# A change to a kernel

A Trainium2 kernel in Tile. Each change is traced through the code before it is run; then its result is given, and at the end why.

## The inputs

From the reference program:

~~~python
D_MODEL = 2048
BATCH = 1
SEQ = 512
DEPTH = 1
HEAD_DIM = 128
D_MIX = D_MODEL
A_HEADS = (D_MIX // 2) // HEAD_DIM
A_KV_HEADS = 2
A_WINDOW = 128
A_BLOCK = 128
B_HEADS = (D_MIX // 2) // HEAD_DIM
DILATED_PATTERNS = ((128, 1), (512, 4), (2048, 16))
B_BLOCK = 64
ROT_DIM = HEAD_DIM // 4
ROPE_THETA = 500000.0
D_FF = 4 * D_MODEL
PLE_DIM = 256
ALPHA = (2.0 * DEPTH) ** 0.25
BETA = (8.0 * DEPTH) ** -0.25
LN_EPS = 1e-5
RMS_EPS = 1e-6
NEG_INF = -1e30
A_Q = A_HEADS * HEAD_DIM
A_KV = A_KV_HEADS * HEAD_DIM
B_QKV = B_HEADS * HEAD_DIM
D_IN = A_Q + 2 * A_KV + 3 * B_QKV
kernel_name = "hybrid_window_gqa_dilated_attn_deepnorm"
_first_inputs = setup_inputs
_narrow_inputs = setup_inputs
~~~

The reference program's inputs, by name, type and shape:

~~~text
x: float32 [1, 512, 2048]
p: float32 [1, 1, 512, 256]
positions: int32 [1, 512]
w_in: float32 [1, 2048, 4608]
sink_a: float32 [1, 8]
gn_a: float32 [1, 1024]
gn_b: float32 [1, 1024]
w_o: float32 [1, 2048, 2048]
ln1_g: float32 [1, 2048]
ln1_b: float32 [1, 2048]
w1: float32 [1, 2048, 8192]
w2: float32 [1, 8192, 2048]
w_ple: float32 [1, 256, 2048]
w_ple_gate: float32 [1, 2048, 2048]
ln2_g: float32 [1, 2048]
ln2_b: float32 [1, 2048]
~~~

## The kernel

This version passes the check below.

~~~python
import math
from contextlib import ExitStack
import numpy as np
import concourse.bass as bass
import concourse.tile as tile
from concourse import mybir
from concourse.masks import make_identity
from concourse._compat import with_exitstack
F32 = mybir.dt.float32
R32 = mybir.dt.float32r
I32 = mybir.dt.int32
AF = mybir.ActivationFunctionType
ALU = mybir.AluOpType
P = 128
S = 512
D = 2048
NT = D // P
HD = 128
NQ = S // P
FF = 8192
FC = 1024
NFC = FF // FC
PLE = 256
ALPHA = 2.0 ** 0.25
LN_EPS = 1e-5
RMS_EPS = 1e-6
NEG = -1e30
SCALE = HD ** -0.5
THETA = 500000.0
PAT = ((128, 1), (512, 4), (2048, 16))
WIN = 128
@with_exitstack
def block_kernel(ctx: ExitStack, tc: tile.TileContext, xT, xn, pT, positions, w_in, w_o, w_gate, w_ple,
                 w1, w2, vecs, lnb, sink, mask_a, mask_b, rot, out):
    nc = tc.nc
    const = ctx.enter_context(tc.tile_pool(name="const", bufs=1))
    st = ctx.enter_context(tc.tile_pool(name="st", bufs=4))
    dr = ctx.enter_context(tc.tile_pool(name="dr", bufs=1, space=bass.MemoryType.DRAM))
    wp = ctx.enter_context(tc.tile_pool(name="wp", bufs=1))
    xpc = tc.tile_pool(name="xp", bufs=1)
    xp = xpc.__enter__()
    p1 = tc.tile_pool(name="p1", bufs=1, side="right")
    ph1 = p1.__enter__()
    pool = {"x": (xp, 32), "q": (ph1, 12), "ss": (ph1, 2)}
    pus = tc.tile_pool(name="pu", bufs=4, space=bass.MemoryType.PSUM)
    pss = tc.tile_pool(name="ps", bufs=4, space=bass.MemoryType.PSUM, side="right")
    ps = {"u": pus.__enter__(), "s": pss.__enter__()}
    def t_f(name, tag, dt=F32, rows=P):
        pl, n = pool[tag]
        return pl.tile([rows, S], dt, name=name, tag=tag, bufs=n)
    def w_tile(name, tag, shape=(P, 1024), dt=F32):
        return wp.tile(list(shape), dt, name=name, tag=tag, bufs=WB[tag])
    def pair(name, tag="c"):
        return w_tile(name, tag, (P, 2, S))
    def block(name, tag="g"):
        return w_tile(name, tag, (P, 4, HS))
    def bank(name="u", bufs=4):
        return ps[name].tile([P, S], F32, name=name, tag=name, bufs=bufs)
    def split(src, name, tag):
        hi = t_f(name + "h", tag, R32)
        lo = t_f(name + "l", tag, R32)
        nc.scalar.activation(hi, src, AF.Copy)
        nc.vector.tensor_tensor(lo, src, hi.bitcast(F32), op=ALU.subtract)
        return hi, lo
    def w_load(src, tag):
        t = w_tile("w" + tag, tag)[:, :src.shape[1]]
        (nc.gpsimd if tag == "k" else nc.sync).dma_start(t, src)
        return t
    def w_split(t):
        n = t.shape[1]
        hi = w_tile("wh", "wh", dt=R32)[:, :n]
        lo = w_tile("wl", "wl", dt=R32)[:, :n]
        nc.scalar.activation(hi, t, AF.Copy)
        nc.vector.tensor_tensor(lo, t, hi.bitcast(F32), op=ALU.subtract)
        return hi, lo
    def mm3(o, w, a, start, stop):
        wh, wl = w
        ah, al = a
        nc.tensor.matmul(o, wh, ah, start=start, stop=False)
        nc.tensor.matmul(o, wh, al, start=False, stop=False)
        nc.tensor.matmul(o, wl, ah, start=False, stop=stop)
    def piece_mm(o, raw, acts, k0):
        wh, wl = w_split(raw)
        for j in range(raw.shape[1] // P):
            k = k0 + j
            c = slice(j * P, (j + 1) * P)
            mm3(o, (wh[:, c], wl[:, c]), acts[k], k == 0, k == NT - 1)
    def unit(src, acts, mid=None):
        o = bank()
        for g in range(2):
            piece_mm(o, w_load(src[:, g * 1024:(g + 1) * 1024], "r"), acts, 8 * g)
            if g == 0 and mid:
                mid()
        return o
    def group(srcs, acts, n, then):
        os = [bank() for _ in srcs]
        for g in range(0, NT, 4 * n):
            for u, (o, src) in enumerate(zip(os, srcs)):
                raw = w_load(src[:, g * P:(g + 4 * n) * P], "r")
                then(g, u)
                piece_mm(o, raw, acts, g)
        return os
    y_d = dr.tile([NT, P, S], F32, name="y_d")
    h_d = dr.tile([2, 4, P, 4, HS], F32, name="h_d")
    ple_d = dr.tile([2, 4, P, 2, S], F32, name="ple_d")
    z_d = dr.tile([2, 4, P, 2, S], F32, name="z_d")
    s_d = dr.tile([NFC, 7, P, 4, HS], F32, name="s_d")
    ident = const.tile([P, P], F32, name="ident")
    make_identity(nc, ident)
    ones = const.tile([P, 1], F32, name="ones")
    nc.vector.memset(ones, 1.0)
    vec = const.tile([P, 3, NT], F32, name="vec")
    nsink = const.tile([P, 8], F32, name="nsink")
    snk = const.tile([P, 8], F32, name="snk")
    ma = w_tile("ma", "q")[:, :640]
    mb = w_tile("mb", "q")[:, :896]
    x_hl = [None] * NT
    x_at = {(0, 0): range(4), (0, 1): (4,), (0, 2): (5,), (0, 3): (6, 7)}
    x_at.update({(4, u): (8 + 2 * u, 9 + 2 * u) for u in range(4)})
    def load_x(g, u):
        for k in x_at.get((g, u), ()):
            r = t_f("xr", "q")
            nc.sync.dma_start(r, xT[k])
            x_hl[k] = split(r, "x", "x")
    os0 = group([w_in[u] for u in range(4)], x_hl, 1, load_x)
    nc.gpsimd.dma_start(vec, vecs)
    nc.gpsimd.dma_start(snk, bass.AP(tensor=sink.tensor, offset=sink.offset, ap=[[0, P], [1, 8]]))
    nc.sync.dma_start(ma, mask_a)
    nc.sync.dma_start(mb, mask_b)
    nc.vector.tensor_scalar(nsink, snk, -1.0, None, op0=ALU.mult)
    cosr = ph1.tile([32, S], F32, name="cosr")
    sinr = ph1.tile([32, S], F32, name="sinr")
    rc = const.tile([32, 2], F32, name="rc")
    nc.gpsimd.dma_start(rc, rot)
    pi = t_f("pi", "q", I32, 32)
    nc.gpsimd.dma_start(pi, bass.AP(tensor=positions.tensor, offset=positions.offset, ap=[[0, 32], [1, S]]))
    ang = t_f("ang", "q", F32, 32)
    nc.vector.tensor_copy(ang, pi)
    nc.vector.tensor_scalar(ang, ang, rc[:, 0:1], None, op0=ALU.mult)
    qi = t_f("qi", "q", I32, 32)
    qf = t_f("qf", "q", F32, 32)
    nc.vector.tensor_scalar(qi, ang, 1.0 / (2 * math.pi), None, op0=ALU.mult)
    nc.vector.tensor_copy(qf, qi)
    for c in PI2:
        nc.vector.scalar_tensor_tensor(ang, qf, -c, ang, op0=ALU.mult, op1=ALU.add)
    for lim, op in ((math.pi, ALU.is_gt), (-math.pi, ALU.is_lt)):
        nc.vector.tensor_scalar(qf, ang, lim, None, op0=op)
        for c in PI2:
            s = -c if lim > 0 else c
            nc.vector.scalar_tensor_tensor(ang, qf, s, ang, op0=ALU.mult, op1=ALU.add)
    nc.vector.tensor_scalar(ang, ang, PI_LO, -PI_LO, op0=ALU.min, op1=ALU.max)
    nc.scalar.activation(sinr, ang, AF.Sin)
    nc.vector.tensor_scalar(qf, ang, -1.0, None, op0=ALU.mult)
    nc.vector.tensor_tensor(qf, qf, ang, op=ALU.max)
    nc.vector.tensor_scalar(qf, qf, -1.0, math.pi / 2, op0=ALU.mult, op1=ALU.add)
    nc.scalar.activation(cosr, qf, AF.Sin)
    nc.vector.tensor_scalar(sinr, sinr, rc[:, 1:2], None, op0=ALU.mult)
    swap = [(i + 16) % 32 for i in range(32)]
    def rope_split(o):
        raw = t_f("qr", "q")
        nc.scalar.activation(raw, o, AF.Copy)
        sw = t_f("sw", "q", F32, 32)
        nc.vector.stream_shuffle(sw, raw[:32], swap)
        nc.vector.tensor_tensor(sw, sw, sinr, op=ALU.mult)
        nc.vector.tensor_tensor(raw[:32], raw[:32], cosr, op=ALU.mult)
        nc.vector.tensor_tensor(raw[:32], raw[:32], sw, op=ALU.add)
        return split(raw, "q", "q")
    def v_copy(o):
        raw = t_f("vr", "q")
        nc.scalar.activation(raw, o, AF.Copy)
        return raw
    def v_split(raw):
        pt = bank("s")
        for i in range(NQ):
            nc.tensor.transpose(pt[:, i * P:(i + 1) * P], raw[:, i * P:(i + 1) * P], ident)
        return split(pt, "v", "q")
    SPAN = {True: [(0, NQ)] * NQ, False: [(0, 2), (0, 3), (1, 3), (2, 2)]}
    KEYS = {True: [(b, 0, NQ) for b in range(NQ)],
            False: [(0, 0, 2), (3, 2, 4), (1, 0, 3), (2, 1, 4)]}
    class Head:
        def __init__(self, h, wide):
            self.h, self.wide = h, wide
            self.mask = mb if wide else ma
        def scores(self, q, k):
            wide = self.wide
            mx = st.tile([P, NQ], F32, name="mx")
            self.e = []
            for i, (k0, nk) in enumerate(SPAN[wide]):
                o = bank("s")[:, :nk * P]
                qs = slice(i * P, (i + 1) * P)
                kr = slice(k0 * P, (k0 + nk) * P)
                mm3(o, (q[0][:, qs], q[1][:, qs]), (k[0][:, kr], k[1][:, kr]), True, True)
                if i % 2 == 0:
                    es = pair("e")
                e = es[:, i % 2, :nk * P]
                off = (384 if wide else 256) + (k0 - i) * P
                nc.vector.tensor_tensor_reduce(e, o, self.mask[:, off:off + nk * P], 1.0, -3e38,
                                               op0=ALU.add, op1=ALU.max, accum_out=mx[:, i:i + 1])
                self.e.append(e)
            nm = st.tile([P, NQ], F32, name="nm")
            if wide:
                nc.vector.tensor_scalar(nm, mx, -SCALE, None, op0=ALU.mult)
            else:
                h = self.h
                nc.vector.tensor_scalar(nm, mx, -SCALE, nsink[:, h:h + 1], op0=ALU.mult, op1=ALU.min)
                sk = st.tile([P, NQ], F32, name="sk")
                nc.scalar.activation(sk, nm, AF.Exp, bias=snk[:, h:h + 1])
            den = st.tile([P, NQ], F32, name="den")
            rd = st.tile([P, NQ], F32, name="rd")
            for i, e in enumerate(self.e):
                nc.scalar.activation(e, e, AF.Exp, bias=nm[:, i:i + 1], scale=SCALE, accum_out=den[:, i:i + 1])
            if not wide:
                nc.vector.tensor_tensor(den, den, sk, op=ALU.add)
            nc.vector.reciprocal(rd, den)
            for i, e in enumerate(self.e):
                nc.vector.tensor_scalar(e, e, rd[:, i:i + 1], None, op0=ALU.mult)
        def turn(self):
            self.p = ph, pl = ph1.tile([P, NQ, S], R32, name="ph"), ph1.tile([P, NQ, S], R32, name="pl")
            for i, (k0, nk) in enumerate(SPAN[self.wide]):
                pt = bank("s").rearrange("p (a b) -> p a b", b=P)[:, :nk]
                for j in range(nk):
                    nc.tensor.transpose(pt[:, j], self.e[i][:, j * P:(j + 1) * P], ident)
                c = slice(i * P, (i + 1) * P)
                nc.scalar.activation(ph[:, k0:k0 + nk, c], pt, AF.Copy)
                nc.vector.tensor_tensor(pl[:, k0:k0 + nk, c], pt, ph[:, k0:k0 + nk, c].bitcast(F32),
                                        op=ALU.subtract)
        def values(self, v, ss, os):
            ph, pl = self.p
            o = bank("s")
            keys = KEYS[self.wide]
            for n, (b, q0, q1) in enumerate(keys):
                c = slice(q0 * P, q1 * P)
                r = slice(b * P, (b + 1) * P)
                mm3(o[:, c], (v[0][:, r], v[1][:, r]), (ph[:, b, c], pl[:, b, c]), n == 0, n == NQ - 1)
            if self.h % 2 == 0:
                os.append(pair("o", "k" if self.wide else "g"))
            ot = os[-1][:, self.h % 2]
            nc.scalar.activation(ot, o, AF.Copy)
            if ss is None:
                ss = t_f("ss", "ss")
                nc.scalar.activation(ss, o, AF.Square)
            else:
                sq = t_f("sq", "q")
                nc.scalar.activation(sq, o, AF.Square)
                nc.vector.tensor_tensor(ss, ss, sq, op=ALU.add)
            return ss
    def col_sums(o, src, i0):
        for i in range(NQ):
            nc.tensor.matmul(o[:, i0 + i:i0 + i + 1], src[:, i * P:(i + 1) * P], ones,
                             start=True, stop=True)
    def rsqrt(r, v):
        n = list(v.shape)
        a = st.tile(n, I32, name="ra")
        nc.vector.tensor_scalar(a, v.bitcast(I32), 1, None, op0=ALU.arith_shift_right)
        nc.vector.tensor_scalar(r.bitcast(I32), a, -1.0, float(0x5F3759DF), op0=ALU.mult, op1=ALU.add)
        t = st.tile(n, F32, name="rt")
        for _ in range(3):
            nc.vector.tensor_tensor(t, r, r, op=ALU.mult)
            nc.vector.scalar_tensor_tensor(t, t, -0.5, v, op0=ALU.mult, op1=ALU.mult)
            nc.vector.scalar_tensor_tensor(r, t, 1.5, r, op0=ALU.add, op1=ALU.mult)
    def spread(o, cols):
        for i in range(NQ):
            nc.tensor.matmul(o[:, i * P:(i + 1) * P], cols[:, i:i + 1].to_broadcast([P, P]), ident,
                             start=True, stop=True)
    def rms_stats(ss):
        so = bank("s")
        col_sums(so, ss, 0)
        v = st.tile([P, NQ], F32, name="v")
        nc.vector.tensor_scalar(v, so[:, :NQ], 1.0 / 1024, RMS_EPS, op0=ALU.mult, op1=ALU.add)
        r = st.tile([P, NQ], F32, name="r")
        rsqrt(r, v)
        return r
    def rms_scale(os, r, g0):
        ro = bank("s")
        spread(ro, r)
        rb = t_f("rb", "ss")
        nc.scalar.activation(rb, ro, AF.Copy)
        for j, o in enumerate(os):
            for i in range(2):
                g = g0 + 2 * j + i
                nc.vector.scalar_tensor_tensor(o[:, i], o[:, i], vec[:, 0, g:g + 1], rb, op0=ALU.mult, op1=ALU.mult)
            k = g0 + 2 * j
            nc.sync.dma_start(y_d[k:k + 2].rearrange("k p s -> p k s"), o)
    oA, oB = [], []
    ssA = ssB = None
    kA = [rope_split(os0[0]), rope_split(os0[2])]
    rA = [v_copy(os0[1]), v_copy(os0[3])]
    vA = []
    H, Q = [], []
    def early(h):
        if h == 0:
            vA.extend(v_split(r) for r in rA)
        if h >= 2:
            H[h - 2].turn()
        if 1 <= h <= 8:
            H.append(Head(h - 1, False))
            H[-1].scores(Q[h - 1], kA[(h - 1) // 4])
    def late(h):
        nonlocal ssA
        ssA = H[h].values(vA[h // 4], ssA, oA)
    for h in range(8):
        o = unit(w_in[4 + h], x_hl, lambda: early(h))
        Q.append(rope_split(o))
        if h >= 2:
            late(h - 2)
    V = None
    for h in range(8):
        w = w_in[12 + 3 * h:15 + 3 * h]
        hd = Head(h, True)
        def k_mid():
            nonlocal V
            if h == 0:
                early(8)
            else:
                V = v_split(V)
        def q_mid():
            nonlocal rA
            if h == 0:
                early(9)
            if h == 1:
                rA = rms_stats(ssA)
        k = rope_split(unit(w[0], x_hl, k_mid))
        if h == 0:
            late(6)
        else:
            last.turn()
        q = rope_split(unit(w[1], x_hl, q_mid))
        if h == 0:
            late(7)
        else:
            ssB = last.values(V, ssB, oB)
        o = unit(w[2], x_hl, (lambda: hd.scores(q, k)) if h < 7 else None)
        V = v_copy(o)
        last = hd
        if h == 1:
            rms_scale(oA, rA, 0)
    xpc.__exit__(None, None, None)
    sac = tc.tile_pool(name="sa", bufs=2)
    sa = sac.__enter__()
    hd.scores(q, k)
    g_d = dr.tile([2, 4, P, 2, S], F32, name="g_d")
    def embed(g, p, bank, tag):
        wh, wl = w_split(w_load(w_ple[g], "r"))
        for th in range(2):
            e = pair("pe", tag)
            for i in range(2):
                o = bank()
                t = 2 * th + i
                c = slice(t * P, (t + 1) * P)
                for k in range(2):
                    d = slice(k * S, (k + 1) * S)
                    mm3(o, (p[k][0][:, c], p[k][1][:, c]), (wh[:, d], wl[:, d]), k == 0, k == 1)
                nc.scalar.activation(e[:, i], o, AF.Copy)
            nc.scalar.dma_start(ple_d[th, g], e)
    p_hl = []
    for k in range(2):
        r = t_f("pr", "q")
        nc.sync.dma_start(r, pT[k])
        p_hl.append(split(r, "p", "q"))
    def s_tile(name, tag, shape=(P, 4, HS), dt=F32):
        pl = sa if tag[1] in "1567" else sb
        return pl.tile(list(shape), dt, name=name, tag=tag, bufs=2)
    def put(sg, p, src, key=None):
        hi, lo = (s_tile(f"s{p}{c}", f"s{p}{c}", dt=R32) for c in "hl")
        nc.scalar.activation(hi, src, AF.Copy)
        nc.vector.tensor_tensor(lo, src, hi.bitcast(F32), op=ALU.subtract)
        sg[key or p] = hi, lo
    sy = [{}, {}]
    def y_block(g, i):
        x = block("qh")
        k0 = 8 * (i % 2) + 4 * g
        c = slice((i // 2) * HS, (i // 2 + 1) * HS)
        nc.sync.dma_start(x, y_d[k0:k0 + 4, :, c].rearrange("k p t -> p k t"))
        return x
    def plain(nh, kh, o, steps=range(4)):
        for k in steps:
            wh, wl = w_split(w_load(w_o[0, 2 * kh + nh, k], "r"))
            for j in range(2):
                i = 2 * (k % 2) + j
                c = slice(j * S, (j + 1) * S)
                for t in range(NQ):
                    ah, al = sy[k // 2][((1, 2), (21, 4))[t // 2][kh]]
                    x = slice((t % 2) * P, (t % 2 + 1) * P)
                    first, end = kh == k == j == 0, kh == j == 1 and k == 3
                    nc.tensor.matmul(o[t], ah[:, i, x], wh[:, c], start=first, stop=False)
                    nc.tensor.matmul(o[t], al[:, i, x], wh[:, c], start=False, stop=False)
                    nc.tensor.matmul(o[t], ah[:, i, x], wl[:, c], start=False, stop=end)
    zs = {}
    def x_load(th, n, z):
        nc.scalar.dma_start(z, xn[th * HS:(th + 1) * HS, n * S:(n + 1) * S].rearrange("(t p) s -> p t s", p=P))
    def plain_out(nh, o):
        for th in range(2):
            zs[th, nh] = z = pair("xt", "g")
            x_load(th, nh, z)
            for i in range(2):
                nc.vector.scalar_tensor_tensor(z[:, i], z[:, i], ALPHA, o[2 * th + i], op0=ALU.mult, op1=ALU.add)
            take_stats(th, nh, z)
    bs = [st.tile([P, 4, nc.vector.BN_STATS_DIM], F32, name=f"bs{t}", bufs=1) for t in range(NQ)]
    def take_stats(th, n, z):
        for i in range(2):
            nc.vector.bn_stats(bs[2 * th + i][:, n], z[:, i])
    def row_stats(th):
        mv = st.tile([P, 2, nc.vector.BN_AGGR_DIM], F32, name="mv")
        for i in range(2):
            nc.vector.bn_aggr(mv[:, i], bs[2 * th + i])
        v = st.tile([P, 2], F32, name="v2")
        nc.vector.tensor_scalar(v, mv[:, :, 1], LN_EPS, None, op0=ALU.add)
        r = st.tile([P, 2], F32, name="r2")
        rsqrt(r, v)
        return mv, r
    for g in range(2):
        put(sy[g], 1, y_block(g, 0))
        put(sy[g], 7, y_block(g, 2), 21)
    embed(0, p_hl, bank, "g")
    V = v_split(V)
    embed(1, p_hl, bank, "g")
    hd.turn()
    o = [bank() for _ in range(NQ)]
    plain(0, 0, o, range(2))
    ssB = hd.values(V, ssB, oB)
    plain(0, 0, o, range(2, 3))
    rB = rms_stats(ssB)
    plain(0, 0, o, range(3, 4))
    rms_scale(oB, rB, 8)
    p1.__exit__(None, None, None)
    pss.__exit__(None, None, None)
    sbc = tc.tile_pool(name="sb", bufs=2, side="right")
    sb = sbc.__enter__()
    ps["c"] = ps["pt"] = ctx.enter_context(tc.tile_pool(name="pc", bufs=1, space=bass.MemoryType.PSUM, side="right"))
    for g in range(2):
        put(sy[g], 2, y_block(g, 1))
        put(sy[g], 4, y_block(g, 3))
    def y_sums(g):
        x = y_block(g, 3)
        nc.vector.tensor_tensor(x, x, y_block(g, 2), op=ALU.add)
        put(sy[g], 5, x)
        nc.vector.tensor_tensor(x, x, y_block(g, 0), op=ALU.subtract)
        put(sy[g], 6, x)
        y = y_block(g, 1)
        nc.vector.tensor_tensor(y, y, x, op=ALU.subtract)
        put(sy[g], 3, y)
    plain(0, 1, o, range(2))
    y_sums(0)
    plain(0, 1, o, range(2, 4))
    y_sums(1)
    plain_out(0, o)
    pus.__exit__(None, None, None)
    ps["a"] = ps["b"] = ctx.enter_context(tc.tile_pool(name="pa", bufs=1, space=bass.MemoryType.PSUM))
    def chain(c):
        return ps[c].tile([P, 2, S], F32, name=c, tag=c, bufs=1)
    def pt_bank(shape=(P, S)):
        return ps["pt"].tile(list(shape), F32, name="pt", tag="pt", bufs=2)
    o = chain("c")
    o = [o[:, 0], o[:, 1], pt_bank(), pt_bank()]
    plain(1, 0, o)
    for g in range(2):
        x, y = y_block(g, 0), y_block(g, 2)
        nc.vector.tensor_tensor(x, x, y, op=ALU.subtract)
        put(sy[g], 7, x)
    plain(1, 1, o)
    plain_out(1, o)
    def factors(g, sg):
        q = {}
        def get(*ks):
            for i in ks:
                q[i] = block("qh")
                nc.sync.dma_start(q[i], h_d[g, i])
        def b2():
            get(0, 2)
            nc.vector.tensor_tensor(q[2], q[0], q[2], op=ALU.subtract)
            put(sg, 7, q[2])
        def b3():
            get(1, 3)
            nc.vector.tensor_tensor(q[1], q[1], q[3], op=ALU.subtract)
            nc.vector.tensor_tensor(q[1], q[1], q[2], op=ALU.add)
            put(sg, 3, q[1])
        return [b2, b3, lambda: put(sg, 4, q[3])]
    def f_factors(m, sg):
        at = {False: {}, True: {}}
        for p in range(1, 8):
            for g in range(2):
                def step(p=p, g=g):
                    x = block("qs", "q")
                    nc.sync.dma_start(x, s_d[2 * m + g, p - 1])
                    put(sg[g], p, x)
                late = p in LATE
                at[late].setdefault(LATE[p][g] if late else STEPS.index((p, 2 * g + 1)) + 2, []).append(step)
        return at
    def strassen(src, sg, read, hold=False, between={}, steps=None):
        bank = {c: chain(c) for c in "abc"}
        b11, b12, b21, b22, t1, t2, t3, t4 = ({} for _ in range(8))
        def get(b, k, q, tag):
            if k not in b:
                b[k] = w_load(src(k, q), tag)
            return b[k]
        def sum4(k):
            if k not in t4:
                t4[k] = t2[k]
                nc.vector.tensor_tensor(t4[k], get(b21, k, 2, "r"), t2[k], op=ALU.subtract)
            return t4[k]
        def sum3(k, b):
            x = b12[k] if hold else w_load(src(k, 1), "q")
            nc.vector.tensor_tensor(x, b, x, op=ALU.subtract)
            t3[k] = x
            return x
        def factor(p, k):
            if p == 1:
                return get(b11, k, 0, "r")
            if p == 5:
                spent = k in b11
                x, y = get(b11, k, 0, "r"), get(b12, k, 1, "g" if hold else "q")
                get(t2, k, 3, "k")
                t1[k] = x if spent else y
                nc.vector.tensor_tensor(t1[k], y, x, op=ALU.subtract)
                nc.vector.tensor_tensor(t2[k], t2[k], t1[k], op=ALU.subtract)
                return t1[k]
            if p == 6:
                return t2[k]
            if p == 3:
                x = w_load(src(k, 3), "r")
                if k not in t3:
                    sum3(k, x)
                return x
            if p == 7:
                return t3[k] if k in t3 else sum3(k, w_load(src(k, 3), "r"))
            if p == 2:
                return get(b21, k, 2, "r")
            return sum4(k)
        for n, (p, k) in enumerate(steps or STEPS):
            for f in between.get(n, ()):
                f()
            ch, first = CHAIN[p]
            wh, wl = w_split(factor(p, k))
            if p == 6 and k in b21:
                sum4(k)
            sh, sl = sg[k // 2][p]
            skip = not first
            for j in range(2):
                i = 2 * (k % 2) + j
                c = slice(j * S, (j + 1) * S)
                for t in range(2):
                    x = slice(t * P, (t + 1) * P)
                    o = bank[ch][:, t]
                    nc.tensor.matmul(o, sh[:, i, x], wh[:, c], start=first and k == 0 and j == 0, stop=False,
                                     skip_group_check=skip)
                    nc.tensor.matmul(o, sl[:, i, x], wh[:, c], start=False, stop=False, skip_group_check=skip)
                    nc.tensor.matmul(o, sh[:, i, x], wl[:, c], start=False, stop=k == 3 and j == 1,
                                     skip_group_check=skip)
            if k == 3:
                read(p, bank[ch])
    def quarters(done, tags={}):
        c = {}
        def read(p, b):
            q = READ[p]
            if p in (1, 5, 6, 4):
                c[q] = pair(f"c{q[0]}{q[1]}", tags.get(q, "c"))
                nc.scalar.activation(c[q], b, AF.Copy)
            else:
                nc.vector.tensor_tensor(c[q], c[q], b, op=ALU.add)
            if p in LAST:
                done(*q, c[q])
        return read
    sh = [{}, {}]
    ha = {}
    def turned(th, n):
        z, g = zs[th, n], n % 2
        nc.gpsimd.dma_start(z_d[th, n], z)
        i = 2 * th + n // 2
        ha[g, i] = x = s_tile("ha", {0: "s4h", 1: "s4l", 2: "s7h", 3: "s7l"}[i])
        for b0 in (0, 2):
            pt = pt_bank((P, 2, HS))
            for b in range(2):
                for t in range(2):
                    nc.tensor.transpose(pt[:, b, t * P:(t + 1) * P], z[:, t, (b0 + b) * P:(b0 + b + 1) * P], ident)
            for b in range(2):
                j = 4 * n + b0 + b
                nc.scalar.activation(x[:, b0 + b], pt[:, b], AF.Identity, bias=vec[:, 2, j:j + 1],
                                     scale=vec[:, 1, j:j + 1])
        nc.gpsimd.dma_start(h_d[g, i], x)
    def norm_rows(th):
        mv, r = row_stats(th)
        for n in (0, 2, 1, 3):
            for i in range(2):
                z = zs[th, n][:, i]
                nc.vector.tensor_scalar(z, z, mv[:, i, 0:1], r[:, i:i + 1], op0=ALU.subtract, op1=ALU.mult)
            turned(th, n)
            g = n % 2
            if th == 1 and n >= 2:
                x = ha[g, 3]
                nc.vector.tensor_tensor(x, x, ha[g, 2], op=ALU.add)
                put(sh[g], 5, x)
            if th == 0 and n < 2:
                put(sh[g], 1, ha[g, 0])
                x = ha[g, 3]
                nc.vector.tensor_tensor(x, x, ha[g, 0], op=ALU.subtract)
                put(sh[g], 6, x)
            if th == 0 and n >= 2:
                put(sh[g], 2, ha[g, 1])
    def mixed(th, nh, y):
        n = 2 + nh
        z = s_tile("xt", "s1h", (P, 2, S))
        x_load(th, n, z)
        zs[th, n] = y
        nc.vector.scalar_tensor_tensor(y, z, ALPHA, y, op0=ALU.mult, op1=ALU.add)
        take_stats(th, n, y)
        if (th, 5 - n) in zs:
            norm_rows(th)
            if th == 1:
                ph, pl = (s_tile(f"p{c}", "s1l", (P, 2, S), R32) for c in "hl")
                r = pair("pr", "q")
                nc.sync.dma_start(r, pT.rearrange("k p s -> p k s"))
                nc.scalar.activation(ph, r, AF.Copy)
                nc.vector.tensor_tensor(pl, r, ph.bitcast(F32), op=ALU.subtract)
                rest.append([(ph[:, k], pl[:, k]) for k in range(2)])
    rest = []
    strassen(lambda k, q: w_o[1, q, k], sy, quarters(mixed, {(1, 0): "k"}), steps=ENDS)
    for g in range(2, 4):
        embed(g, rest[0], pt_bank, "q")
    steps = [factors(g, sh[g]) for g in range(2)]
    mid = {3 + 2 * n: [f] for n, f in enumerate(steps[0] + steps[1])}
    for c in range(2):
        def gated(th, nh, g, c=c):
            nc.scalar.activation(g, g, AF.Sigmoid)
            nc.scalar.dma_start(g_d[th, 2 * c + nh], g)
        strassen(lambda k, q, c=c: w_gate[c, q, k], sh, quarters(gated), between=mid if c == 0 else {},
                 steps=FIRST5 if c == 0 else None)
    def residual(th, n):
        t = {}
        def load():
            for name, d in (("zn", z_d), ("sg", g_d), ("pl", ple_d)):
                t[name] = pair(name, "g")
                nc.sync.dma_start(t[name], d[th, n])
            t["gb"] = pair("gb", "g")
            nc.sync.dma_start(t["gb"], bass.AP(tensor=lnb.tensor, offset=lnb.offset + n * S,
                                               ap=[[0, P], [D, 2], [1, S]]))
        def scaled():
            nc.vector.tensor_tensor(t["sg"], t["sg"], t["pl"], op=ALU.mult)
            for i in range(2):
                z = t["zn"][:, i]
                nc.vector.scalar_tensor_tensor(z, z, ALPHA, t["gb"][:, 0], op0=ALU.mult, op1=ALU.mult)
        def summed():
            for i in range(2):
                z = t["zn"][:, i]
                nc.vector.scalar_tensor_tensor(z, t["gb"][:, 1], ALPHA, z, op0=ALU.mult, op1=ALU.add)
            nc.vector.tensor_tensor(t["zn"], t["zn"], t["sg"], op=ALU.add)
            nc.gpsimd.dma_start(z_d[th, n], t["zn"])
        return load, scaled, summed
    sf = [{}, {}]
    at = f_factors(0, sf)
    for n in range(NFC):
        f = {}
        mid = dict(at[False]) if n == NFC - 1 else {}
        for i, step in zip((6, 10, 13), residual(n % 2, n // 2)):
            mid[i] = mid.get(i, []) + [step]
        def squared(th, nh, x, n=n, f=f):
            f[th, nh] = y = block("f")
            for i in range(2):
                pt = pt_bank((P, 4, P))
                for b in range(4):
                    nc.tensor.transpose(pt[:, b], x[:, i, b * P:(b + 1) * P], ident)
                nc.scalar.activation(y[:, :, i * P:(i + 1) * P], pt, AF.Relu)
            nc.scalar.activation(y, y, AF.Square)
            def keep(p, t, eng=nc.gpsimd):
                eng.dma_start(s_d[n, p - 1], t)
            if (th, nh) != (1, 0):
                keep({(0, 0): 1, (0, 1): 2, (1, 1): 4}[th, nh], y, nc.scalar)
            else:
                nc.vector.tensor_tensor(f[1, 1], f[1, 0], f[1, 1], op=ALU.add)
                keep(5, f[1, 1])
            if (th, nh) == (0, 0):
                nc.vector.tensor_tensor(f[1, 0], f[0, 0], f[1, 0], op=ALU.subtract)
                keep(7, f[1, 0])
                nc.vector.tensor_tensor(f[1, 1], f[1, 1], f[0, 0], op=ALU.subtract)
                keep(6, f[1, 1])
                nc.vector.tensor_tensor(f[0, 1], f[0, 1], f[1, 1], op=ALU.subtract)
                keep(3, f[0, 1])
        strassen(lambda k, q, n=n: w1[n, q, k], sh, quarters(squared), between=mid)
    gb = []
    def last_sum(c):
        z, ends = {}, []
        for q in ((0, 0), (1, 1), (0, 1), (1, 0)):
            z[q] = x = pair("zl", "q" if q == (1, 0) else "c")
            nc.sync.dma_start(x, z_d[q[0], 2 * c + q[1]])
        def read(p, b):
            q = READ[p]
            nc.vector.tensor_tensor(z[q], z[q], b, op=ALU.add)
            if p in LAST:
                for t in range(2):
                    nc.vector.bn_stats(bs[2 * q[0] + t][:, 2 * c + q[1]], z[q][:, t])
                if c == 0:
                    nc.gpsimd.dma_start(z_d[q[0], q[1]], z[q])
            if p in LAST:
                ends.append(q[0])
                if c == 1 and ends.count(q[0]) == 2:
                    finish(q[0], z)
            if c == 1 and p == 5:
                for n in range(2):
                    gb.append([])
                    for i in range(2):
                        x = s_tile("gb", ("s5h", "s5l")[i], (P, 1024))
                        off = lnb.offset + (2 + i) * D + n * 1024
                        nc.gpsimd.dma_start(x, bass.AP(tensor=lnb.tensor, offset=off, ap=[[0, P], [1, 1024]]))
                        gb[n].append(x)
        return read
    def finish(th, z):
        mv, r = row_stats(th)
        for i in range(2):
            t = 2 * th + i
            x = s_tile("zf", ("s1h", "s1l")[th], (P, 2, S))
            nc.sync.dma_start(x, z_d[th, 0:2, :, i].rearrange("n p s -> p n s"))
            rows = slice(t * P, (t + 1) * P)
            for y, n, k in ((x.rearrange("p n s -> p (n s)"), 0, 2), (z[th, 0][:, i], 2, 1), (z[th, 1][:, i], 3, 1)):
                c = slice(n * S, (n + k) * S)
                g, b = gb[n // 2]
                o = slice((n % 2) * S, (n % 2 + k) * S)
                nc.vector.scalar_tensor_tensor(y, y, mv[:, i, 0:1], g[:, o], op0=ALU.subtract, op1=ALU.mult)
                nc.vector.scalar_tensor_tensor(y, y, r[:, i:i + 1], b[:, o], op0=ALU.mult, op1=ALU.add)
                nc.sync.dma_start(out[rows, c], y)
    NM = NFC // 2
    for m in range(NM):
        more = m < NM - 1
        late = at[True]
        if more:
            nsf = [{}, {}]
            at = f_factors(m + 1, nsf)
        for c in range(2):
            def read(p, b, c=c):
                e = pair("ev")
                nc.scalar.activation(e, b, AF.Copy)
                nc.gpsimd.dma_start(z_d[READ[p][0], 2 * c + READ[p][1]], e, accum_op=ALU.add)
            mid = late if c == 0 else at[False] if more else {}
            strassen(lambda k, q, m=m, c=c: w2[m, c, q, k], sf, read if more else last_sum(c), True, mid,
                     STEPS if more or c == 0 else ENDS)
        if more:
            sf = nsf
    sac.__exit__(None, None, None)
    sbc.__exit__(None, None, None)
HS = S // 2
WB = {"r": 4, "q": 2, "k": 4, "wh": 3, "wl": 3, "c": 3, "g": 4}
STEPS = ((1, 0), (1, 1), (5, 0), (1, 2), (5, 1), (1, 3), (5, 2), (6, 0), (5, 3), (6, 1), (6, 2), (6, 3),
         (3, 0), (7, 0), (3, 1), (7, 1), (3, 2), (7, 2), (3, 3), (7, 3),
         (2, 0), (4, 0), (4, 1), (2, 1), (4, 2), (4, 3), (2, 2), (2, 3))
LATE = {2: (12, 16), 4: (14, 18)}
TAIL = STEPS[12:]
FIRST1 = ((1, 0), (1, 1), (1, 2), (1, 3), (5, 0), (5, 1), (5, 2), (6, 0), (5, 3), (6, 1), (6, 2), (6, 3)) + TAIL
FIRST5 = ((5, 0), (5, 1), (5, 2), (5, 3), (1, 0), (1, 1), (1, 2), (1, 3), (2, 0), (6, 0), (6, 1), (6, 2), (6, 3),
          (3, 0), (7, 0), (3, 1), (7, 1), (3, 2), (7, 2), (3, 3), (7, 3),
          (2, 1), (4, 0), (4, 1), (4, 2), (2, 2), (4, 3), (2, 3))
ENDS = STEPS[:12] + ((2, 0), (7, 0), (7, 1), (7, 2), (7, 3), (2, 1), (4, 0), (4, 1), (4, 2), (4, 3),
                     (3, 0), (2, 2), (3, 1), (3, 2), (2, 3), (3, 3))
CHAIN = {1: ("a", True), 6: ("a", False), 7: ("a", False), 4: ("a", False), 5: ("b", True), 3: ("b", False),
         2: ("c", True)}
READ = {1: (0, 0), 2: (0, 0), 6: (0, 1), 3: (0, 1), 5: (1, 1), 7: (1, 1), 4: (1, 0)}
LAST = (2, 3, 7, 4)
PI2 = []
_r = 2 * math.pi
for _b in (4, 12, 20):
    _c = math.floor(_r * 2.0 ** _b) / 2.0 ** _b if _b < 20 else float(np.float32(_r))
    PI2.append(_c)
    _r -= _c
PI_LO = float(np.nextafter(np.float32(math.pi), np.float32(0)))
def _units(w, kt):
    n = w.shape[1] // P
    return np.ascontiguousarray(w.reshape(kt, P, n, P).transpose(2, 1, 0, 3)).reshape(n, P, kt * P)
def _quarters(w, rows):
    n = w.shape[1] // 1024
    t = w.reshape(-1, P, n, 2, S)
    t = np.stack([t[r] for r in rows])
    t = t.reshape(2, -1, 2, P, n, 2, S).transpose(4, 0, 5, 1, 3, 2, 6)
    return np.ascontiguousarray(t).reshape(n, 4, -1, P, 1024)
def _constants():
    p = np.arange(P)[:, None]
    d = np.arange(640)[None, :] - 256 - p
    ma = np.where(np.abs(d) <= WIN, 0.0, NEG).astype(np.float32)
    d = np.arange(896)[None, :] - 384 - p
    n = sum(((d % r == 0) & (np.abs(d) <= w // 2)).astype(np.int64) for w, r in PAT)
    mb = np.where(n > 0, np.log(np.maximum(n, 1)) / SCALE, NEG).astype(np.float32)
    f = (THETA ** (-np.arange(0, 32, 2, dtype=np.float64) / 32)).astype(np.float32)
    rot = np.stack([np.concatenate([f, f]), np.repeat(np.float32([-1, 1]), 16)], axis=1)
    return ma, mb, np.ascontiguousarray(rot)
def kernel(x, p, positions, w_in, sink_a, gn_a, gn_b, w_o, ln1_g, ln1_b, w1, w2, w_ple, w_ple_gate,
           ln2_g, ln2_b):
    import concourse.bacc as _bacc
    from concourse.bass_utils import run_bass_kernel_spmd as _run
    a = {k: np.asarray(v) for k, v in locals().items() if not k.startswith("_")}
    cols = [1024, 1280, 1152, 1408] + [128 * h for h in range(8)]
    for h in range(8):
        cols += [2560 + 128 * h, 1536 + 128 * h, 3584 + 128 * h]
    wi = _units(a["w_in"][0], 16)[np.array(cols) // P]
    wple = a["w_ple"][0].reshape(2, P, 4, S).transpose(2, 1, 0, 3)
    halves = [np.arange(8), np.arange(8, 16)]
    w2 = []
    for m in range(NFC // 2):
        rows = [np.concatenate([16 * m + 8 * g + 4 * kh + np.arange(4) for g in range(2)]) for kh in range(2)]
        w2.append(_quarters(a["w2"][0], rows))
    gn = np.concatenate([a["gn_a"][0], a["gn_b"][0]])
    vecs = np.stack([v.reshape(NT, P).T for v in
                     (gn, a["ln1_g"][0], a["ln1_b"][0])], axis=1)
    ma, mb, rot = _constants()
    arrays = {
        "xT": a["x"][0].T.reshape(NT, P, S),
        "xn": a["x"][0],
        "pT": a["p"][0, 0].T.reshape(2, P, S),
        "positions": a["positions"],
        "w_in": wi,
        "w_o": _quarters(a["w_o"][0], halves),
        "w_gate": _quarters(a["w_ple_gate"][0], halves),
        "w_ple": wple.reshape(4, P, 1024),
        "w1": _quarters(a["w1"][0], halves),
        "w2": np.stack(w2),
        "vecs": vecs,
        "lnb": np.stack([a[k][0] for k in ("ln1_g", "ln1_b", "ln2_g", "ln2_b")]),
        "sink": a["sink_a"],
        "mask_a": ma,
        "mask_b": mb,
        "rot": rot,
    }
    arrays = {f"in_{k}": np.ascontiguousarray(v) for k, v in arrays.items()}
    nc = _bacc.Bacc("TRN2", target_bir_lowering=False, num_devices=1)
    args = [nc.dram_tensor(k, v.shape, mybir.dt.from_np(v.dtype), kind="ExternalInput").ap()
            for k, v in arrays.items()]
    out = nc.dram_tensor("out_0", (S, D), F32, kind="ExternalOutput").ap()
    with tile.TileContext(nc) as tc:
        block_kernel(tc, *args, out)
    r = _run(nc, [arrays], core_ids=[0])
    got = r.results[0]["out_0"]
    return np.ascontiguousarray(got).reshape(1, S, D)
~~~

## The check

Each version is built for the chip and then run in the instruction-level simulator with its race detector on. The run must end, and the outputs must be finite and agree with the reference within bounds. A version can fail by a data race, a semaphore race, a deadlock, NaN or inf, wrong values, a read of memory that it has not written, or a refusal by the build. The simulator fills memory that was never written with NaN and refuses most reads of bytes that still belong to an earlier tile. Tile gives a tile its slot at its first write; tiles of one tag take their slots in the order in which the code first writes them, while other ready work may be reordered; a deadlock over slots is found when the kernel is built.

## Change 1, to the kernel above

~~~diff
--- before.py
+++ after.py
@@ -339,10 +339,10 @@
     sa = sac.__enter__()
     hd.scores(q, k)
     g_d = dr.tile([2, 4, P, 2, S], F32, name="g_d")
-    def embed(g, p, bank, tag):
+    def embed(g, p, bank, pair_of):
         wh, wl = w_split(w_load(w_ple[g], "r"))
         for th in range(2):
-            e = pair("pe", tag)
+            e = pair_of(th)
             for i in range(2):
                 o = bank()
                 t = 2 * th + i
@@ -366,8 +366,8 @@
         nc.vector.tensor_tensor(lo, src, hi.bitcast(F32), op=ALU.subtract)
         sg[key or p] = hi, lo
     sy = [{}, {}]
-    def y_block(g, i):
-        x = block("qh")
+    def y_block(g, i, tag="g"):
+        x = block("qh", tag)
         k0 = 8 * (i % 2) + 4 * g
         c = slice((i // 2) * HS, (i // 2 + 1) * HS)
         nc.sync.dma_start(x, y_d[k0:k0 + 4, :, c].rearrange("k p t -> p k t"))
@@ -381,20 +381,26 @@
                 for t in range(NQ):
                     ah, al = sy[k // 2][((1, 2), (21, 4))[t // 2][kh]]
                     x = slice((t % 2) * P, (t % 2 + 1) * P)
-                    first, end = kh == k == j == 0, kh == j == 1 and k == 3
+                    first, end = k == j == 0, j == 1 and k == 3
                     nc.tensor.matmul(o[t], ah[:, i, x], wh[:, c], start=first, stop=False)
                     nc.tensor.matmul(o[t], al[:, i, x], wh[:, c], start=False, stop=False)
                     nc.tensor.matmul(o[t], ah[:, i, x], wl[:, c], start=False, stop=end)
     zs = {}
     def x_load(th, n, z):
         nc.scalar.dma_start(z, xn[th * HS:(th + 1) * HS, n * S:(n + 1) * S].rearrange("(t p) s -> p t s", p=P))
-    def plain_out(nh, o):
+    def plain_out(nh, kh, o):
         for th in range(2):
-            zs[th, nh] = z = pair("xt", "g")
-            x_load(th, nh, z)
+            if kh == 0:
+                zs[th, nh] = pair("xt", "g")
+                x_load(th, nh, zs[th, nh])
+            z = zs[th, nh]
             for i in range(2):
-                nc.vector.scalar_tensor_tensor(z[:, i], z[:, i], ALPHA, o[2 * th + i], op0=ALU.mult, op1=ALU.add)
-            take_stats(th, nh, z)
+                if kh == 0:
+                    nc.vector.scalar_tensor_tensor(z[:, i], z[:, i], ALPHA, o[2 * th + i], op0=ALU.mult, op1=ALU.add)
+                else:
+                    nc.vector.tensor_tensor(z[:, i], z[:, i], o[2 * th + i], op=ALU.add)
+            if kh:
+                take_stats(th, nh, z)
     bs = [st.tile([P, 4, nc.vector.BN_STATS_DIM], F32, name=f"bs{t}", bufs=1) for t in range(NQ)]
     def take_stats(th, n, z):
         for i in range(2):
@@ -409,41 +415,50 @@
         rsqrt(r, v)
         return mv, r
     for g in range(2):
-        put(sy[g], 1, y_block(g, 0))
-        put(sy[g], 7, y_block(g, 2), 21)
-    embed(0, p_hl, bank, "g")
+        put(sy[g], 1, y_block(g, 0, "c"))
+        put(sy[g], 7, y_block(g, 2, "c"), 21)
+    embed(0, p_hl, bank, lambda th: pair("pe", "g"))
     V = v_split(V)
-    embed(1, p_hl, bank, "g")
+    embed(1, p_hl, bank, lambda th: pair("pe", "g"))
     hd.turn()
     o = [bank() for _ in range(NQ)]
-    plain(0, 0, o, range(2))
+    plain(0, 0, o, range(1))
     ssB = hd.values(V, ssB, oB)
-    plain(0, 0, o, range(2, 3))
+    plain(0, 0, o, range(1, 2))
     rB = rms_stats(ssB)
-    plain(0, 0, o, range(3, 4))
+    plain(0, 0, o, range(2, 4))
+    plain_out(0, 0, o)
     rms_scale(oB, rB, 8)
+    o = [bank() for _ in range(NQ)]
+    plain(1, 0, o)
+    plain_out(1, 0, o)
     p1.__exit__(None, None, None)
     pss.__exit__(None, None, None)
     sbc = tc.tile_pool(name="sb", bufs=2, side="right")
     sb = sbc.__enter__()
     ps["c"] = ps["pt"] = ctx.enter_context(tc.tile_pool(name="pc", bufs=1, space=bass.MemoryType.PSUM, side="right"))
     for g in range(2):
-        put(sy[g], 2, y_block(g, 1))
-        put(sy[g], 4, y_block(g, 3))
+        put(sy[g], 2, y_block(g, 1, "c"))
+        put(sy[g], 4, y_block(g, 3, "c"))
     def y_sums(g):
-        x = y_block(g, 3)
-        nc.vector.tensor_tensor(x, x, y_block(g, 2), op=ALU.add)
+        x = y_block(g, 3, "c")
+        y = y_block(g, 2, "c")
+        nc.vector.tensor_tensor(x, x, y, op=ALU.add)
         put(sy[g], 5, x)
-        nc.vector.tensor_tensor(x, x, y_block(g, 0), op=ALU.subtract)
+        z = y_block(g, 0, "c")
+        nc.vector.tensor_tensor(x, x, z, op=ALU.subtract)
         put(sy[g], 6, x)
-        y = y_block(g, 1)
+        nc.vector.tensor_tensor(y, z, y, op=ALU.subtract)
+        put(sy[g], 7, y)
+        y = y_block(g, 1, "c")
         nc.vector.tensor_tensor(y, y, x, op=ALU.subtract)
         put(sy[g], 3, y)
+    o = [bank() for _ in range(NQ)]
     plain(0, 1, o, range(2))
     y_sums(0)
     plain(0, 1, o, range(2, 4))
     y_sums(1)
-    plain_out(0, o)
+    plain_out(0, 1, o)
     pus.__exit__(None, None, None)
     ps["a"] = ps["b"] = ctx.enter_context(tc.tile_pool(name="pa", bufs=1, space=bass.MemoryType.PSUM))
     def chain(c):
@@ -452,13 +467,8 @@
         return ps["pt"].tile(list(shape), F32, name="pt", tag="pt", bufs=2)
     o = chain("c")
     o = [o[:, 0], o[:, 1], pt_bank(), pt_bank()]
-    plain(1, 0, o)
-    for g in range(2):
-        x, y = y_block(g, 0), y_block(g, 2)
-        nc.vector.tensor_tensor(x, x, y, op=ALU.subtract)
-        put(sy[g], 7, x)
     plain(1, 1, o)
-    plain_out(1, o)
+    plain_out(1, 1, o)
     def factors(g, sg):
         q = {}
         def get(*ks):
@@ -527,6 +537,11 @@
                 return get(b21, k, 2, "r")
             return sum4(k)
         for n, (p, k) in enumerate(steps or STEPS):
+            for w in list(after):
+                w[0] -= 1
+                if w[0] == 0:
+                    after.remove(w)
+                    w[1]()
             for f in between.get(n, ()):
                 f()
             ch, first = CHAIN[p]
@@ -548,7 +563,8 @@
                                      skip_group_check=skip)
             if k == 3:
                 read(p, bank[ch])
-    def quarters(done, tags={}):
+    after = []
+    def quarters(done, tags={}, wait=2):
         c = {}
         def read(p, b):
             q = READ[p]
@@ -557,7 +573,9 @@
                 nc.scalar.activation(c[q], b, AF.Copy)
             else:
                 nc.vector.tensor_tensor(c[q], c[q], b, op=ALU.add)
-            if p in LAST:
+            if p in LAST and wait:
+                after.append([wait, lambda: done(*q, c[q])])
+            elif p in LAST:
                 done(*q, c[q])
         return read
     sh = [{}, {}]
@@ -586,12 +604,12 @@
             turned(th, n)
             g = n % 2
             if th == 1 and n >= 2:
-                x = ha[g, 3]
-                nc.vector.tensor_tensor(x, x, ha[g, 2], op=ALU.add)
+                x = ha[g, 2]
+                nc.vector.tensor_tensor(x, x, ha[g, 3], op=ALU.add)
                 put(sh[g], 5, x)
             if th == 0 and n < 2:
                 put(sh[g], 1, ha[g, 0])
-                x = ha[g, 3]
+                x = ha[g, 2]
                 nc.vector.tensor_tensor(x, x, ha[g, 0], op=ALU.subtract)
                 put(sh[g], 6, x)
             if th == 0 and n >= 2:
@@ -607,15 +625,15 @@
             norm_rows(th)
             if th == 1:
                 ph, pl = (s_tile(f"p{c}", "s1l", (P, 2, S), R32) for c in "hl")
-                r = pair("pr", "q")
+                r = s_tile("pr", "s1h", (P, 2, S))
                 nc.sync.dma_start(r, pT.rearrange("k p s -> p k s"))
                 nc.scalar.activation(ph, r, AF.Copy)
                 nc.vector.tensor_tensor(pl, r, ph.bitcast(F32), op=ALU.subtract)
                 rest.append([(ph[:, k], pl[:, k]) for k in range(2)])
     rest = []
-    strassen(lambda k, q: w_o[1, q, k], sy, quarters(mixed, {(1, 0): "k"}), steps=ENDS)
+    strassen(lambda k, q: w_o[1, q, k], sy, quarters(mixed, {(1, 0): "k"}, 0), steps=ENDS)
     for g in range(2, 4):
-        embed(g, rest[0], pt_bank, "q")
+        embed(g, rest[0], pt_bank, lambda th: s_tile("pe", ("s6h", "s6l")[th], (P, 2, S)))
     steps = [factors(g, sh[g]) for g in range(2)]
     mid = {3 + 2 * n: [f] for n, f in enumerate(steps[0] + steps[1])}
     for c in range(2):
@@ -729,7 +747,7 @@
                 nc.scalar.activation(e, b, AF.Copy)
                 nc.gpsimd.dma_start(z_d[READ[p][0], 2 * c + READ[p][1]], e, accum_op=ALU.add)
             mid = late if c == 0 else at[False] if more else {}
-            strassen(lambda k, q, m=m, c=c: w2[m, c, q, k], sf, read if more else last_sum(c), True, mid,
+            strassen(lambda k, q, m=m, c=c: w2[m, c, q, k], sf, read if more else last_sum(c), m + c > 0, mid,
                      STEPS if more or c == 0 else ENDS)
         if more:
             sf = nsf
~~~

### Trace

**Step 1. Hunks in order.**
- `embed` takes `pair_of(th)` instead of a tag.
- `y_block` takes a tag; every call now passes `"c"` (3 slots).
- `plain` starts and stops its PSUM group separately for each `kh`.
- `plain_out` takes `kh`: for 0 it scales x into `zs` (tag `g`), for 1 it adds the second half and takes statistics.
- The call order moves: both `kh == 0` products now run before `p1` closes; `put(sy[g], 7, ...)` moves into `y_sums`.
- `strassen` pops a list `after`; `quarters` defers `done` by two steps unless `wait` is 0.
- `norm_rows` keeps its sum in `ha[g, 2]` instead of `ha[g, 3]`.
- `pr` moves from tag `q` to `s1h`; the second `embed` pair moves `pe` from tag `q` to `s6h`/`s6l`.
- The first `w2` product runs with `hold` false.

**Step 2. PSUM groups in `plain`.** Does splitting the group lose a partial sum? With `first = k == j == 0`, each `kh` issues one starting matmul per `o[t]`. For `nh = 0` the first half is read by `plain_out(0, 0, o)`, then `o = [bank() for _ in range(NQ)]` takes fresh `u` tiles. The total becomes ALPHA·x + half 0 + half 1, the value as before. The chunked calls `range(1)`, `range(1, 2)`, `range(2, 4)` cover k = 0..3 once. `tensor_tensor(z, z, o)` has one PSUM input, within the Trainium skill's PSUM page limit of one for VectorE. Closed.

**Step 3. Tag `c` under `y_block`.** `pair("e")` defaults to tag `c`, so `hd.scores(q, k)` holds two of three slots until `hd.turn()`. The four `y_block(g, ., "c")` calls before `turn` each live only through a `put`, so the third slot serves them in turn. In `y_sums`, x, y and z fill three slots; the fourth, `y = y_block(g, 1, "c")`, needs the old y or z, both dead after `put(sy[g], 7, y)`. No cycle here.

**Step 4. Tag `g`.** `plain_out(0, 0)` and `plain_out(1, 0)` take all four `g` slots, after the four `pe` stores drained. Nothing writes a new `g` tile until `factors`, since the `y_block` calls left that tag and the `w_o` product has `hold` false. `zs` tiles are dead after `norm_rows`. Closed.

**Step 5. Key 21 and `put(sy[g], 7)`.** Key 21 holds both slots of `s7h` and `s7l`. Its last reader is `plain(1, 0, o)`, now ahead of `y_sums`. The new 7 factor is z − y, i.e. quarter 0 minus quarter 2, as the removed block computed. y was not altered before that line. Closed.

**Step 6. The deferred `done`.** Could the lambda see a later `q`? `q` is local to each `read` call and `c` to each `quarters` call, so no. With `STEPS`, p = 3 is read at n = 18 and done at 20; p = 7 at 19 and 21; p = 4 at 25 and 27; p = 2 at 27 and at step 1 of the next product. `c[1, 0]` is written at 25, when (0,1) and (1,1) are already done, so three slots suffice. For the last `w1` product, `squared(0, 0)` lands at step 1 of the first `w2` product, with four `f` tiles in `g`; `m + c > 0` keeps b12 out of `g` there. Its b12 loads go to `q`, where `f_factors` takes short-lived blocks at 12, 14, 16 and 18; one q tile lives from (3,k) to (7,k), leaving one free. Closed.

**Step 7. `norm_rows`.** Under `ENDS`, p = 7 and 4 end before 2 and 3, so th = 1 runs first. `ha[g, 2]` becomes ha2 + ha3 after its `h_d` store was issued, and th = 0 then forms ha2 + ha3 − ha0. Same values; the writer precedes the read. Closed.

**Step 8. `pr` in `s1h`.** Factor 1 of `sy` is last read at step 5, and both `xt` tiles of th = 1 die in `mixed`. `r` dies after `pl`, before `put(sh[g], 1, ...)` wants `s1h`. But `ph` and `pl` hold both slots of `s1l`, so the `lo` tiles of `put(sh[g], 1, ha[g, 0])` must await the matmuls of `embed(2)` and `embed(3)`. That is satisfiable only if those embeds can advance without the gate product.

**Step 9. `pe` in `s6h`/`s6l`.** Who holds those slots then? `s_tile` gives `bufs=2`. The writes of tag `s6h` in code order are:
- `sy[0][6]` and `sy[1][6]` in `y_sums`, last read at step 11 of the `w_o` product.
- `sh[0][6]` and `sh[1][6]` by `put(sh[g], 6, x)` in `norm_rows(0)`. That runs inside `mixed` for (0,1), immediately, since this `quarters` call has wait 0 and (3,3) is the last entry of `ENDS`.
- `pe` of `embed(2)`, th = 0, because `for g in range(2, 4): embed(...)` stands after the product.

So `pe` needs a slot of `sh[0][6]` or `sh[1][6]`. These are read by p = 6 in both gate products and all eight `w1` products, each through `sl, sh = sg[k // 2][p]` in effect. Neither slot frees before p = 6 of the eighth `w1` product.

**Step 10. Does anything break that wait?** `embed(2)` th = 0 writes two banks of tag `pt` (`bufs=2`). Their evacuation `nc.scalar.activation(e[:, i], o, AF.Copy)` cannot start, as `e` has no slot. At most two `pt` banks fill, so th = 1 matmuls (the other columns of `ph` and `pl`) never run. `s1l` therefore stays held, and `lo` of `sh[g][1]` is never written. The gate product's p = 1 needs that `lo` and its p = 6 accumulates in the same chain `a` after it; p = 6 in the `w1` products comes later still. Hence `sh[.][6]` waits on the gate product, that on `sh[g][1]`, that on `embed`, and `embed` on `sh[.][6]`. The cycle is closed.

Could reordering rescue it by writing `pe` before `sh[.][6]`? Tiles of one tag are first written in code order, so no. Even without `s1l`, `squared` needs `pt` banks for its transposes, and those are stuck behind `embed`.

**Step 11. A correction of order in step 9.** The unpacking line is `sh, sl = sg[k // 2][p]`; the reader is unchanged by that slip.

**Step 12. Weighing.** The other places close: PSUM groups, tag `c`, tag `g`, deferral, `norm_rows`. The remaining fault is certain on every schedule: `pe` takes a third tile in tags whose two slots hold live gate and `w1` factors. The forecast is a slot deadlock found when the kernel is built.

Verdict before the run: it deadlocks (chance of passing: 4 in 100).

### Result

The version deadlocked.

~~~text
DeadlockException: Deadlock detected!
Tile wk_6496 (needed by I-6497, InstDMACopy from kernel.py::67) is waiting for a slot of tag 'k' of pool 'wp' (bufs=4); all of that tag's slots are held by wk_5882, wk_5906, wk_5930, wk_5963.
Tile s1l_5709 (needed by I-5711, InstTensorTensor from kernel.py::366) is waiting for a slot of tag 's1l' (without tag= or offset=, a tile's tag is its name) of pool 'sa' (bufs=2); all of that tag's slots are held by ph_5548, pl_5549.
Tile wq_6249 (needed by I-6250, InstDMACopy from kernel.py::67) is waiting for a slot of tag 'q' of pool 'wp' (bufs=2); all of that tag's slots are held by wq_6175, wq_6212.
Tile pe_5797 (needed by I-5805, InstActivation from kernel.py::353) is waiting for a slot of tag 's6h' of pool 'sa' (bufs=2); all of that tag's slots are held by s6h_5713, s6h_5764.
Tile pt_5816 (needed by I-5817, InstMatmult from kernel.py::79) is waiting for a slot of tag 'pt' (without tag= or offset=, a tile's tag is its name) of pool 'pc' (bufs=2); all of that tag's slots are held by pt_5798, pt_5806.
Tile wh_6011 (needed by I-6013, InstActivation from kernel.py::73) is waiting for a slot of tag 'wh' (without tag= or offset=, a tile's tag is its name) of pool 'wp' (bufs=3); all of that tag's slots are held by wh_5793, wh_5835, wh_5985.
Tile s4h_6043 (needed by I-6045, InstActivation from kernel.py::365) is waiting for a slot of tag 's4h' (without tag= or offset=, a tile's tag is its name) of pool 'sb' (bufs=2); all of that tag's slots are held by ha_5692, ha_5743.
Tile wr_6173 (needed by I-6174, InstDMACopy from kernel.py::67) is waiting for a slot of tag 'r' of pool 'wp' (bufs=4); all of that tag's slots are held by wr_5902, wr_5926, wr_5959, wr_6065.
If the tiles on a line above must be live at the same time, raise bufs= for their tag or give some of them another tag.
  line 841, in kernel: with tile.TileContext(nc) as tc:
~~~

## Trying a fix

Steps 9 and 10 found it: pe_5797 lacks an s6h slot because s6h_5713 and s6h_5764 are the live sh factors. pt_5816 waits behind pt_5798 and pt_5806, and s1l_5709 behind ph_5548 and pl_5549. Tag g keeps pe out of q, as the change intends.

~~~diff
--- before.py
+++ after.py
@@ -634,5 +634,5 @@
     strassen(lambda k, q: w_o[1, q, k], sy, quarters(mixed, {(1, 0): "k"}, 0), steps=ENDS)
     for g in range(2, 4):
-        embed(g, rest[0], pt_bank, lambda th: s_tile("pe", ("s6h", "s6l")[th], (P, 2, S)))
+        embed(g, rest[0], pt_bank, lambda th: pair("pe", "g"))
     steps = [factors(g, sh[g]) for g in range(2)]
     mid = {3 + 2 * n: [f] for n, f in enumerate(steps[0] + steps[1])}
~~~

The four g slots held zs tiles that die in norm_rows, whose accesses to them need no embed, so all four pe tiles get slots, drain to ple_d and free pt and s1l. The qh blocks of factors come later in g. Shape and pool size stay the same. The risk is a later fault hidden so far, such as the deferred done calls or the first w2 product without hold. Chance of passing: 86 in 100.

The patched version passed the check.

The run confirms that, with `pe` in tag `g`, the build finds no slot cycle and the outputs pass; the patched version was not run on a chip. The patch removes the slot cycle that the messages report. It gives up the `s6h`/`s6l` placement, and the later `qh` blocks of `factors` now queue behind `pe` in `g`. Tag `q`, where the kernel had `pe` before the change, holds no factor of `sh` either; putting `pe` back there was not tried with the rest of the change.

## Why change 1 failed

The rule comes from the message and the code: with `bufs=2` and both slots held by tiles that are read later, a third tile of the tag can be written only if the readers of at least one of the two do not depend on its own work. Here the readers of both did. Before the change `pe` was in tag `q`, which holds no factor of `sh`, and that protected these lines. Tag `g` does the same: its `zs` pairs are read to the end in `norm_rows`, and each `pe` drains through `nc.scalar.dma_start(ple_d[th, g], e)`.

On a chip. The build stops while the instructions are being ordered, so no program exists and nothing reaches a chip.

The trace in hindsight. Steps 8 to 10 decided the case, and they hold apart from one quotation in step 9.

That quotation is "`sl, sh = sg[k // 2][p]`"; the code is `sh, sl = sg[k // 2][p]`, which step 11 gives.

The patched version keeps the deferral, the split groups, the `c` tag, `pr` in `s1h` and `hold` as `m + c > 0`, and it passed with them together. No second fault showed.

To carry over. When a scratch tile is moved into a tag that long-lived operands share, list that tag's writes in code order against its `bufs`, and check whether the last reader of the tiles already there depends on the scratch tile's own work.
